# A change to a kernel

A Trainium2 kernel in raw Bass. Each change is traced through the code before it is run; then its result is given, and at the end why.

## The inputs

From the reference program:

~~~python
D_MODEL = 1024
BATCH = 1
SEQ = 128
DEPTH = 2
DEC_BATCH = 1
DEC_SEQ = 512
PAST_LEN = 128
GRID_W = 64
ATTN_WIDTH = 512
N_HEADS = 8
N_KV_HEADS = 2
HEAD_DIM = 64
GQA = N_HEADS // N_KV_HEADS
ROPE_THETA = 10000.0
ROT_PAIRS = HEAD_DIM // 4
Q_BLOCK = 128
SSM_WIDTH = 512
SSM_HEADS = 8
SSM_HEAD_DIM = 64
SSM_GROUPS = 2
SSM_STATE = 64
CONV_W = 5
CHUNK = 128
N_EXPERTS = 16
EC_FACTOR = 2
EXPERT_FF = 1024
EPS = 1e-6
MIX_WIDTH = ATTN_WIDTH + SSM_WIDTH
Q_DIM = N_HEADS * HEAD_DIM
KV_DIM = N_KV_HEADS * HEAD_DIM
BC_DIM = SSM_GROUPS * SSM_STATE
CONV_DIM = SSM_WIDTH + 2 * BC_DIM
IN_DIM = Q_DIM + 2 * KV_DIM + CONV_DIM + SSM_WIDTH + 2 * SSM_HEADS
SPLITS = (Q_DIM, Q_DIM + KV_DIM, Q_DIM + 2 * KV_DIM, Q_DIM + 2 * KV_DIM + CONV_DIM,
          Q_DIM + 2 * KV_DIM + CONV_DIM + SSM_WIDTH)
kernel_name = "hybrid_attn_ssd_ec_diffusion_step"
~~~

The reference program's inputs, by name, type and shape:

~~~text
x_prompt: float32 [1, 128, 1024]
x_sample: float32 [1, 512, 1024]
cache_k: float32 [1, 2, 128, 2, 64]
cache_v: float32 [1, 2, 128, 2, 64]
state_ssm: float32 [1, 2, 2, 8, 64, 64]
c: float32 [1, 1024]
c_ctx: float32 [1024]
norm1: float32 [2, 1024]
norm2: float32 [2, 1024]
ada_w: float32 [2, 1024, 6144]
ada_b: float32 [2, 6144]
w_in: float32 [2, 1024, 2064]
conv_w: float32 [2, 5, 768]
conv_b: float32 [2, 768]
q_norm: float32 [2, 64]
k_norm: float32 [2, 64]
A_log: float32 [2, 2, 8]
dt_bias: float32 [2, 2, 8]
d_skip: float32 [2, 8]
ssm_norm: float32 [2, 512]
w_out: float32 [2, 1024, 1024]
w_router: float32 [2, 1024, 16]
w_gate: float32 [2, 16, 1024, 1024]
w_up: float32 [2, 16, 1024, 1024]
w_down: float32 [2, 16, 1024, 1024]
~~~

## The kernel

This version passes the check below. Parts that the changes do not touch are left out, as marked.

~~~python
from contextlib import ExitStack
import numpy as np
import concourse.bass as bass
from concourse import mybir
F32 = mybir.dt.float32
F32R = mybir.dt.float32r
I32 = mybir.dt.int32
U32 = mybir.dt.uint32
ALU = mybir.AluOpType
ACT = mybir.ActivationFunctionType
AX = mybir.AxisListType
P = 128
D = 1024
KD = D // P
LAYERS = 2
CTX, LAT = 128, 512
TOK = CTX + LAT
NT = TOK // P
HD = 64
HEADS, KVH = 8, 2
GQ = HEADS // KVH
UN = 1 + GQ * LAT // P
XBC = 768
NC_ = XBC // P
CONV_W = 5
IN_DIM = 2064
# ... lines 27 to 30 left out
GRP = 32
CROW = 32
PAD = 3 * GRP
MAIN = 768
REST = 256
# ... lines 36 to 42 left out
CL = CW + LAT
XL = CL + 4
def conv_cols(t):
    a = 0 if t == 0 else CW + (t - 1) * P
    return slice(a, a + P)
def build(nc, x_prompt, x_sample, cache_k, cache_v, state, vrows, bparams, rope, ada_w, w_in, w_out,
          w_router, w_exp, x_res, new_k, new_v, new_h):
    ctx = ExitStack()
    with ctx:
        def sb(name, shape, dt=F32):
            return ctx.enter_context(nc.sbuf_tensor(name, shape, dt))
        xn_dram = nc.dram_tensor("normed_rows", (TOK, D), F32, kind="Internal").ap()
        arena = sb("arena", [P, KD * IN_DIM + KD * D])
        RA = sb("RA", [P, NT * D])
        ident = sb("ident", [P, P])
# ... lines 58 to 64 stand in the diff
        bp = sb("bp", [P, BCOLS])
        mod = sb("mod", [P, 48, 2])
        amp1 = sb("amp1", [P, KD, 2])
# ... lines 68 to 70 left out
        dt_ = sb("dt_", [P, NT, 16])
        adt = sb("adt", [P, NT, 16])
        dte = sb("dte", [P, NT, 16])
        dts = sb("dts", [P, NT, 16])
        negA = sb("negA", [P, 16])
        cs = sb("cs", [P, 4, NT, 8])
        ncs = sb("ncs", [P, 2, NT, 8])
        ecs = sb("ecs", [P, 2, NT, 8])
        wend = sb("wend", [P, 2, NT, 8])
        etot = sb("etot", [P, 2, NT, 8])
        cds = sb("cds", [P, 3, 2, GQ])
        ckv = sb("ckv", [P, 2, P])
        hst = sb("hst", [P, 2, 2, P])
# ... lines 84 to 100 left out
        def tb(name, shape):
            return trunk.enter_context(nc.sbuf_tensor(name, shape, F32))
        RB = tb("RB", [P, KD * TOK])
        RC = tb("RC", [P, NT * D])
        RD = tb("RD", [P, NT * 256])
        RE = tb("RE", [P, NC_ * XL])
        RF = tb("RF", [P, NC_ * CL])
# ... lines 108 to 110 left out
        PS = ctx.enter_context(nc.psum_tensor("PS", [P, 8 * 512], F32))
        def bank(b, n=512):
            return PS[:, b * 512:b * 512 + n]
        x_t = RA[:, :].rearrange("p (t d) -> p t d", t=NT)
        cat = x_t
        hT = RB[:, :].rearrange("p (j s) -> p j s", j=KD)
# ... lines 117 to 121 left out
        cv = RF[:, :].rearrange("p (c s) -> p c s", c=NC_)
        tokx = RE[:, 0:NT * 640].rearrange("p (t c) -> p t c", t=NT)
        qT = RE[:, 0:GQ * TOK].rearrange("p (m s) -> p m s", m=GQ)
        kT = RE[:, GQ * TOK:GQ * TOK + 768]
# ... lines 126 to 130 left out
        hctx = RF[:, 2048:2560].rearrange("p (r c) -> p r c", r=2)
        probs = RF[:, 0:2560].rearrange("p (i g c) -> p i g c", i=2, g=KVH)
        o_sb = RF[:, 2560:3072]
# ... lines 134 to 143 stand in the diff
        ys = RA[0:SLOT, D:2 * D]
        hid = RA[:, 2 * D:2 * D + MAIN]
        g2r = RA[0:SLOT, 3 * D:4 * D]
# ... lines 147 to 152 left out
        class Signal:
            def __init__(self, name, per, unit=1, primed=False):
                self.sem = ctx.enter_context(nc.semaphore(name))
                self.per, self.unit = per, unit
                self.one = int(primed)
                if primed:
                    primes.append(self.sem)
            def at(self, l, n):
                return l * (self.per * self.unit) + (n * self.unit + self.one)
        class Chain:
# ... lines 163 to 167 left out
            def link(self, ins):
                self.n += 1
                ins.then_inc(self.sem, 1)
                self.eng.wait_ge(self.sem, self.rnd * self.per + self.n)
# ... lines 172 to 174 left out
        pool_consts = ctx.enter_context(nc.semaphore("pool_consts"))
# ... lines 176 to 220 left out
        S_ps = Signal("S_ps", 4)
        h_rdy = Signal("h_rdy", 4)
        hf_ps = Signal("hf_ps", 1)
# ... lines 224 to 236 stand in the diff
        qs_rdy = Signal("qs_rdy", 6)
        hsu_rdy = Signal("hsu_rdy", 1)
        hrs_rdy = Signal("hrs_rdy", 1)
# ... lines 240 to 249 left out
        rinv_rdy = Signal("rinv_rdy", GQ + 1)
        o_ps = Signal("o_ps", GQ + 1)
        o_cp = Signal("o_cp", GQ + 1)
        r_ps = Signal("r_ps", GQ + 1)
        o_ev = Signal("o_ev", GQ + 1)
# ... lines 255 to 304 left out
        def _(sp):
# ... lines 306 to 308 left out
            with each_layer(sp) as l:
# ... lines 310 to 312 left out
                sp.dma_start(bp[:, :], row(bparams).to_broadcast([P, BCOLS])).then_inc(vec_in.sem, 16)
# ... lines 314 to 353 left out
                for j in range(6):
                    if j == 0:
                        sp.wait_ge(ip_ps.sem, ip_ps.at(l, 27))
                    elif j == 1:
                        sp.wait_ge(o_ps.sem, o_ps.at(l, GQ + 1))
# ... lines 359 to 372 left out
        def _(pe):
            mm = nc.tensor.matmul
# ... lines 375 to 410 left out
            def hidden(E):
                pe.wait_ge(hm_rdy.sem, 3 * E + 3)
                for j in range(6):
                    o = 2560 + j * P if j < 4 else (6 + j - 4) * 512 + 384
                    last = nc.tensor.transpose(PS[:, o:o + P], hid[:, j * P:(j + 1) * P], ident[:, :])
                last.then_inc(ht_ps.sem, 1)
            def down(E):
                pe.wait_ge(ys_rdy.sem, E + 1)
                pe.wait_ge(hd_rdy.sem, E + 1)
                for k in range(KD):
# ... lines 421 to 423 left out
                    flags = dict(stop=(k == KD - 1), skip_group_check=True)
                    first = k == 0
                    tok = lambda grp: hdT[:, k, GRP * grp:GRP * (grp + 1)]
                    for q in range(3):
                        mm(PS[GRP * q:GRP * (q + 1), 1536:2048], tok(q), w[:, 0:512], start=first, **flags)
                    for grp in range(2):
                        mm(PS[96:P, 1536 + grp * REST:1536 + (grp + 1) * REST], tok(grp), w[:, MAIN:D],
                           start=first and grp == 0, **flags)
                    for q in range(3):
                        mm(PS[GRP * q:GRP * (q + 1), 2048:2304], tok(q), w[:, 512:MAIN], start=first, **flags)
                    last = mm(PS[96:P, 2048:2304], tok(2), w[:, MAIN:D], start=first, **flags)
# ... lines 435 to 441 stand in the diff
                pe.wait_ge(silc_rdy.sem, silc_rdy.at(l, 1))
                last = None
                for c in range(8):
                    i = c % 4
                    pe.wait_ge(ada_in[i].sem, ada_in[i].at(l, c // 4 + 1))
                    for b in range(3):
                        for q in range(4):
                            a = i * 6144 + (4 * b + q) * 512
                            last = mm(PS[32 * q:32 * q + 2, (1 + b) * 512:(2 + b) * 512], silc[:, c, :], arena[:, a:a + 512],
                                      start=(c == 0), stop=(c == 7), skip_group_check=True)
# ... lines 452 to 454 left out
                for b in range(3):
                    for i in range(4):
                        o = (4 + b) * 512 + i * P
                        last = nc.tensor.transpose(PS[:, o:o + P], mrows[:, b, i * P:(i + 1) * P], ident[:, :])
# ... lines 459 to 493 left out
                mm(PS[:, 120:160], ones[:, :], adt[:, :, 8:16], start=True, stop=True).then_inc(cs_ps.sem, 1)
                pe.wait_ge(h0_in.sem, h0_in.at(l, 8))
                for r in range(2):
                    for m in range(2):
                        last = nc.tensor.transpose(PS[:, 512 + (2 * r + m) * P:512 + (2 * r + m + 1) * P],
                                                   hst[:, r, m, :], ident[:, :])
                last.then_inc(h0_ps.sem, 1)
                pe.wait_ge(xs_rdy.sem, xs_rdy.at(l, NC_))
                for t in range(NT):
# ... lines 503 to 505 left out
                    for c in range(5):
                        last = nc.tensor.transpose(PS[:, b * 512 + c * P:b * 512 + (c + 1) * P],
                                                   cv[:, c, conv_cols(t)], ident[:, :])
                    last.then_inc(tok_ps.sem, 1)
                pe.wait_ge(tok_ev.sem, tok_ev.at(l, NT))
                for s in range(4):
                    pe.wait_ge(xw_rdy.sem, xw_rdy.at(l, s + 1))
                    for r, t in ((0, F_STEP[s]), (1, B_STEP[s])):
                        for g in range(2):
                            o = (4 + s) * 512 + r * 256
                            last = mm(PS[g * HD:(g + 1) * HD, o:o + 256], tokx[:, t, 512 + g * HD:512 + (g + 1) * HD],
# ... lines 517 to 566 stand in the diff
                pe.wait_ge(ckv_in.sem, ckv_in.at(l, 2))
                for i in range(6):
                    src = ckv[:, 0, :] if i == 1 else kv_t[:, (0, 0, 1, 2, 3, 4)[i], 0:P]
                    last = nc.tensor.transpose(PS[:, i * P:(i + 1) * P], src, ident[:, :])
                last.then_inc(qkT_ps.sem, 1)
                for t in range(NT):
                    pe.wait_ge(q_rdy.sem, q_rdy.at(l, t + 1))
                    for m in range(GQ):
                        o = (2 + t) * 512 + m * P
                        last = nc.tensor.transpose(PS[:, o:o + P], q_t[:, t, m * P:(m + 1) * P], ident[:, :])
# ... lines 577 to 579 left out
                def qk(u):
                    t, m = unit(u)
                    pe.wait_ge(p_rdy.sem, p_rdy.at(l, 2 * u)) if u else None
                    if u == 0:
                        for m in range(GQ):
# ... lines 585 to 670 left out
                pe.wait_ge(o_ev.sem, o_ev.at(l, GQ + 1))
# ... lines 672 to 739 left out
        def _(act):
            A = nc.scalar.activation
            def squares(l, use, t, src, out):
                if t:
                    act.wait_ge(ss_rdy.sem, ss_rdy.at(l, use * NT + t))
                A(out, src, ACT.Square, accum_out=ss[:, use, t:t + 1]).then_inc(ss_rdy.sem, 1)
# ... lines 746 to 784 left out
            with each_layer(act) as l:
# ... lines 786 to 807 left out
                def conv_silu(c):
                    act.wait_ge(conv_rdy.sem, conv_rdy.at(l, c + 1))
                    A(cv[:, c, :], cv[:, c, :], ACT.Silu).then_inc(xs_rdy.sem, 1)
                for c in range(NC_):
# ... lines 812 to 814 left out
                    A(cv[:, c, :], xin[:, c, 0:CL], ACT.Identity, scale=vp[:, R_CW + c:R_CW + c + 1],
                      bias=vp[:, R_CB + c:R_CB + c + 1]).then_inc(tap0.sem, 1)
# ... lines 817 to 825 left out
                for t in range(NT):
                    b = bank(n % 8)
                    act.wait_ge(ip_ps.sem, ip_ps.at(l, n + 1))
                    A(q_t[:, t, :].rearrange("p (m g d) -> p g m d", m=GQ, g=KVH),
                      b.rearrange("p (g m d) -> p g m d", g=KVH, m=GQ), ACT.Copy).then_inc(ip_ev.sem, 1)
                    n += 1
                for t in range(NT):
                    act.wait_ge(ip_ps.sem, ip_ps.at(l, n + 1))
                    A(z_t[:, t, :], bank(n % 8), ACT.Silu).then_inc(ip_ev.sem, 1)
                    n += 1
                A(negA[:, :], bp[:, B_AL:B_AL + 16], ACT.Exp)
                act.wait_ge(dt_abs.sem, dt_abs.at(l, 1))
                A(dte[:, :, :], dts[:, :, :], ACT.Exp, scale=-1.0).then_inc(dt_e.sem, 1)
                act.wait_ge(cs_rdy.sem, cs_rdy.at(l, 1))
                A(ecs[:, :, :, :], cs[:, 0:2, :, :], ACT.Exp)
                A(etot[:, :, :, :], cs[:, 2:4, :, :], ACT.Exp)
                A(wend[:, :, :, :], wend[:, :, :, :], ACT.Exp).then_inc(cs_e.sem, 1)
                for t in range(NT):
# ... lines 844 to 862 stand in the diff
                        for g in range(2):
                            h = g * GQ + 2 * m
                            dst = new_h[bass.ds(l, 1), r, h:h + 2].rearrange("a h p n -> (a h p) n")
# ... lines 866 to 871 left out
                for t in (3, 4):
                    act.wait_ge(qkT_ps.sem, qkT_ps.at(l, t + 2))
                    A(qT[:, :, t * P:(t + 1) * P], bank(2 + t).rearrange("p (m s) -> p m s", m=GQ), ACT.Copy).then_inc(qkT_act.sem, 1)
                act.wait_ge(qkT_ps.sem, qkT_ps.at(l, 6))
                act.wait_ge(y_done.sem, y_done.at(l, NT))
                act.dma_start(xr, x_res.rearrange("(t p) d -> p t d", p=P)).then_inc(x2_in.sem, 16)
                def unnormed(n):
# ... lines 879 to 881 left out
                    A(o_sb, bank(7), ACT.Copy).then_inc(o_cp.sem, 1)
                for u in range(UN):
# ... lines 884 to 888 left out
                    for g in range(KVH):
# ... lines 890 to 892 left out
                        if u == 0:
                            for m in range(GQ):
                                last = A(probs[:, 0, g, m * P:(m + 1) * P], PS[:, g * 1024 + m * P:g * 1024 + (m + 1) * P], ACT.Exp,
                                         bias=nmax[:, 0, m, g:g + 1], accum_out=psum_[:, 0, m, g:g + 1])
                        else:
                            last = A(probs[:, u % 2, g, :], PS[:, g * 1024:g * 1024 + LAT + P], ACT.Exp,
                                     bias=nmax[:, t, m, g:g + 1], accum_out=psum_[:, t, m, g:g + 1])
# ... lines 900 to 905 left out
                for g in (1, 3):
                    act.wait_ge(tg_ps.sem, tg_ps.at(l, TG_PS[1] + g + 1))
                    A(hT[:, 4 + g, CTX:TOK], bank((4, 5, 6, 0, 1)[g]), ACT.Copy, scale=vp[:, R_SN + g:R_SN + g + 1]).then_inc(tg_act.sem, 1)
# ... lines 909 to 920 left out
                A(aff[:, :, :], aff[:, :, :], ACT.Exp).then_inc(lg_e.sem, 1)
# ... lines 922 to 934 left out
        def _(dve):
# ... lines 936 to 939 left out
            link = chain.link
            def also(sig, ins, l, n):
                ins.then_inc(sig.sem, 1)
                dve.wait_ge(sig.sem, sig.at(l, n))
            def mean_eps(l, use, t, width):
                i = use * NT + t
                dve.wait_ge(ss_rdy.sem, ss_rdy.at(l, i + 1))
                V.tensor_scalar(rs[:, use, t:t + 1], ss[:, use, t:t + 1], 1.0 / width, EPS, ALU.mult, ALU.add).then_inc(u_rdy.sem, 1)
# ... lines 948 to 967 left out
            def column(ch, l, e, i, out, sig):
                ins = V.tensor_scalar(out, col[:, i, bass.ds(e, 1)] if not isinstance(e, int) else col[:, i, e:e + 1],
                                      1.0, None, ALU.mult)
                if sig:
                    ins.then_inc(sig.sem, 1)
            def tokens_in(ch, l, e):
                n = l * (EXP + 1) + e
                dve.wait_ge(xT_ps.sem, n + 1)
                for i, (m, op) in enumerate(((amp2[:, :, :], ALU.mult), (mod[:, 24:32, :], ALU.add))):
                    for st, a, w in ((1, 0, CAP_L), (0, CAP_L, CAP_C)):
# ... lines 978 to 980 left out
                        ins = V.tensor_tensor(out, rows, v, op)
                    if i == 0:
                        ch.link(ins)
                ins.then_inc(xe_rdy.sem, 1)
# ... lines 985 to 991 left out
            def rows_out(l, e, E):
                dve.wait_ge(landed.sem, E + 1)
                column(None, l, e, 1, idx_s[:, :], None)
                V.tensor_scalar(gcur[:, :].unsqueeze(2), gall[:, :, e:e + 1] if isinstance(e, int) else gall[:, :, bass.ds(e, 1)],
# ... lines 996 to 1000 left out
                for g, n in enumerate((GRP, GRP, CAP_C)):
                    o = 1536 + g * REST
                    ins = V.scalar_tensor_tensor(ys[GRP * g:GRP * g + n, MAIN:D], PS[PAD:PAD + n, o:o + REST], gcur[PAD:PAD + n, g:g + 1],
                                                 g2x[0:n, g // 2, :], ALU.mult, ALU.mult)
                ins.then_inc(ys_rdy.sem, 1)
# ... lines 1006 to 1009 left out
            V.memset(mhalf[:, :], -0.5).then_inc(dve_consts, 1)
            V.memset(top[:, :, :], 0.0).then_inc(dve_consts, 1)
            V.memset(gall[:, :, :], 0.0)
# ... lines 1013 to 1019 stand in the diff
                also(vp_rdy, V.tensor_copy(vp[:, :], bank(0, VROWS)), l, 1)
                V.memset(xin[:, :, 0:2], 0.0)
                V.memset(xin[:, :, 2 + CTX:CW + 2], 0.0)
# ... lines 1023 to 1030 left out
                for q in (2, 3):
                    ins = V.tensor_copy(mrows[32 * q:32 * q + 2, :, :], PS[32 * q:32 * q + 2, 512:2048].rearrange("p (b c) -> p b c", b=3))
                ins.then_inc(rows_dve.sem, 1)
                dve.wait_ge(mod_ps.sem, mod_ps.at(l, 1))
                for b in range(3):
                    src = bank(4 + b).rearrange("p (i q c) -> p q i c", i=4, q=4)[:, :, :, 0:2]
                    ins = V.tensor_tensor(mod[:, 16 * b:16 * b + 16, :].rearrange("p (q i) s -> p q i s", q=4), src,
                                          vp[:, 16 * b:16 * b + 16].rearrange("p (q i) -> p q i", q=4).unsqueeze(3).broadcast_to([P, 4, 4, 2]), ALU.add)
# ... lines 1039 to 1044 left out
                for c in range(NC_):
                    dve.wait_ge(tap0.sem, tap0.at(l, c + 1))
                    for w in range(1, CONV_W):
                        r_ = R_CW + w * NC_ + c
                        ins = V.scalar_tensor_tensor(cv[:, c, :], xin[:, c, w:w + CL], vp[:, r_:r_ + 1], cv[:, c, :], ALU.mult, ALU.add)
                        if w < CONV_W - 1:
                            link(ins)
                    ins.then_inc(conv_rdy.sem, 1)
# ... lines 1053 to 1062 left out
                V.tensor_scalar(hs[:, :, :], hs[:, :, :], 1.0 / HD, EPS, ALU.mult, ALU.add).then_inc(hsu_rdy.sem, 1)
                dve.wait_ge(hrs_rdy.sem, hrs_rdy.at(l, 1))
                k4 = kv_t[:, :, 0:P].rearrange("p t (h d) -> p t h d", h=KVH)
                for h in range(KVH):
# ... lines 1067 to 1077 left out
                    ins = V.tensor_tensor(hi, tm[2], tm[3], ALU.add)
                    if h == KVH - 1:
                        ins.then_inc(k_rdy.sem, 1)
                link(V.tensor_scalar(bp[:, B_QN:B_QN + HD], bp[:, B_QN:B_QN + HD], HD ** -0.5, None, ALU.mult))
                for t in range(NT):
# ... lines 1083 to 1092 left out
                    link(V.tensor_tensor(tm[3], lo, si, ALU.mult))
                    V.tensor_tensor(lo, tm[0], tm[1], ALU.subtract)
                    V.tensor_tensor(hi, tm[2], tm[3], ALU.add).then_inc(q_rdy.sem, 1)
                dve.wait_ge(dt_e.sem, dt_e.at(l, 1))
                link(V.tensor_scalar(dts[:, :, :], dte[:, :, :], 2.0, None, ALU.add))
                link(V.reciprocal(dts[:, :, :], dts[:, :, :]))
                link(V.tensor_tensor(dts[:, :, :], dts[:, :, :], dte[:, :, :], ALU.mult))
                link(V.tensor_tensor(dte[:, :, :], dts[:, :, :], dts[:, :, :], ALU.mult))
                link(V.tensor_scalar(dt_[:, :, :], dte[:, :, :], 1.0 / 15, None, ALU.mult))
                for d in (13, 11, 9, 7, 5, 3):
                    link(V.scalar_tensor_tensor(dt_[:, :, :], dt_[:, :, :], 1.0 / d, dte[:, :, :], ALU.add, ALU.mult))
                link(V.scalar_tensor_tensor(dt_[:, :, :], dt_[:, :, :], 1.0, dts[:, :, :], ALU.add, ALU.mult))
                link(V.tensor_scalar(dtr[:, :, :], dtr[:, :, :], 0.0, None, ALU.max))
                link(V.scalar_tensor_tensor(dt_[:, :, :], dt_[:, :, :], 2.0, dtr[:, :, :], ALU.mult, ALU.add))
                V.scalar_tensor_tensor(adt[:, :, :], dt_[:, :, :], -1.0, negA[:, :].unsqueeze(1).broadcast_to([P, NT, 16]),
                                       ALU.mult, ALU.mult).then_inc(a_rdy.sem, 1)
                dve.wait_ge(cs_ps.sem, cs_ps.at(l, 1))
                link(V.tensor_copy(cs[:, :, :, :].rearrange("p a t h -> p (a t h)"), PS[:, 0:160]))
                V.tensor_scalar(ncs[:, :, :, :], cs[:, 0:2, :, :], -1.0, None, ALU.mult)
                V.tensor_tensor(wend[:, :, :, :], cs[:, 2:4, :, :], cs[:, 0:2, :, :], ALU.subtract).then_inc(cs_rdy.sem, 1)
                dve.wait_ge(cs_e.sem, cs_e.at(l, 1))
                for g in range(2):
                    rows = slice(g * HD, (g + 1) * HD)
                    for s in range(1, 4):
                        for r, t in ((0, F_STEP[s]), (1, B_STEP[s])):
                            V.tensor_copy(cds[rows, s - 1, r, :], etot[rows, r, t, g * GQ:(g + 1) * GQ])
# ... lines 1119 to 1122 left out
                link(V.tensor_copy(hprev[:, 0, :, :].rearrange("p r c -> p (r c)"), bank(1)))
                for s in range(4):
                    dve.wait_ge(S_ps.sem, S_ps.at(l, s + 1))
                    if s == 0:
                        V.tensor_copy(hctx.rearrange("p r c -> p (r c)"), bank(4)).then_inc(h_rdy.sem, 1)
                        continue
                    dcy = cds[:, s - 1, :, :].rearrange("p r h -> p (r h)").unsqueeze(2).broadcast_to([P, 8, HD])
                    old = hprev[:, s - 1, :, :].rearrange("p r (h c) -> p (r h) c", c=HD)
# ... lines 1131 to 1174 stand in the diff
                    dve.wait_ge(qkT_ps.sem, qkT_ps.at(l, t + 2))
                    V.tensor_copy(qT[:, :, t * P:(t + 1) * P], bank(2 + t).rearrange("p (m s) -> p m s", m=GQ)).then_inc(qkT_dve.sem, 1)
                def turned(u, g):
# ... lines 1178 to 1181 left out
                    if u == 0:
                        last = V.tensor_copy(pTc[:, g, :], bank(4 + g))
                    else:
                        q_ = slice((t - 1) * P, t * P)
                        last = V.tensor_copy(pT[:, m % 2, g, 0:4, q_], bank(4 + g).rearrange("p (k s) -> p k s", k=4))
# ... lines 1187 to 1189 left out
                def inverse(n):
                    dve.wait_ge(p_rdy.sem, p_rdy.at(l, 2 * (4 * n + 1)))
                    s_ = slice(0, 1) if n == 0 else slice(1, NT)
                    m_ = slice(0, GQ) if n == 0 else slice(n - 1, n)
                    V.reciprocal(rinv[:, s_, m_, :], psum_[:, s_, m_, :]).then_inc(rinv_rdy.sem, 1)
                def attended(n):
# ... lines 1196 to 1198 left out
                    V.tensor_tensor(out, shape(bank(7)), shape(o_sb), ALU.mult).then_inc(o_ev.sem, 1)
                for u in range(UN + 1):
                    if u:
                        turned(u - 1, 0)
                    if u < UN:
                        t, m = unit(u)
                        dve.wait_ge(s_ps.sem, s_ps.at(l, u + 1))
                        for g in range(KVH):
                            if u == 0:
                                ins = V.tensor_reduce(nmax[:, 0, :, g:g + 1], PS[:, g * 1024:g * 1024 + 512].rearrange("p (m s) -> p m s", m=GQ),
                                                      AX.X, ALU.max, negate=True)
                            else:
                                ins = V.tensor_reduce(nmax[:, t, m, g:g + 1], PS[:, g * 1024:g * 1024 + LAT + P], AX.X, ALU.max, negate=True)
                            ins.then_inc(max_rdy.sem, 1)
# ... lines 1213 to 1222 left out
                for g in (0, 2, 4):
                    dve.wait_ge(tg_ps.sem, tg_ps.at(l, TG_PS[1] + g + 1))
                    b = bank((4, 5, 6, 0, 1)[g])
                    if g < 4:
                        ins = V.tensor_scalar(hT[:, 4 + g, CTX:TOK], b, vp[:, R_SN + g:R_SN + g + 1], None, ALU.mult)
                    else:
                        for i in range(4):
                            ins = V.tensor_scalar(hT[:, 4 + i, 0:CTX], b[:, i * P:(i + 1) * P], vp[:, R_SN + i:R_SN + i + 1], None, ALU.mult)
                    ins.then_inc(tg_dve.sem, 1)
# ... lines 1232 to 1234 left out
                def shifted(t):
                    dve.wait_ge(tg_ps.sem, tg_ps.at(l, TG_PS[2] + t + 1))
                    st = min(t, 1)
                    for j in range(4):
                        o = (4 + 2 * (t % 2)) * 512 + j * P
                        ins = V.tensor_scalar(hT[:, j, t * P:(t + 1) * P], PS[:, o:o + P], amp2[:, j, st:st + 1], mod[:, 24 + j, st:st + 1],
                                              ALU.mult, ALU.add)
                    ins.then_inc(tg_dve.sem, 1)
# ... lines 1243 to 1268 left out
                for i in range(CAP_L // 8):
# ... lines 1270 to 1272 left out
                    if i + 1 < CAP_L // 8:
                        ins = V.match_replace(nxt, topv[:, o], cur, -1.0)
# ... lines 1275 to 1281 left out
                for st, rows, a, n in ((1, 0, 0, CAP_L), (0, CROW, CAP_L, CAP_C)):
                    V.tensor_copy(top[0:EXP, 0, a:a + n], topv[rows:rows + EXP, 0:n])
                    ins = V.tensor_scalar(top[0:EXP, 1, a:a + n], topu[rows:rows + EXP, 0:n], float(CTX * st), None, ALU.add)
                ins.then_inc(top_rdy.sem, 1)
# ... lines 1286 to 1310 left out
        def _(pool):
            G = nc.gpsimd
            TT = G.tensor_tensor
            def hold_here(before):
                pool.wait_ge(held.sem, before)
                TT(pgate[:, 0:1], pgate[:, 0:1], pgate[:, 0:1], ALU.add).then_inc(held.sem, 1)
            G.memset(pgate[:, :], 0.0).then_inc(pool_consts, 1)
            G.memset(ident[:, :], 0.0).then_inc(pool_consts, 1)
            pool.wait_ge(pool_consts, 2)
            pool.wait_ge(dve_consts, 4)
            G.affine_select(out=ident[:, :], in_=ident[:, :], compare_op=ALU.not_equal, fill=1.0, base=0,
                            pattern=[[-1, P]], channel_multiplier=1).then_inc(pool_consts, 1)
            G.affine_select(out=upto[:, :], in_=ones[:, :], compare_op=ALU.is_ge, fill=0.0, base=0,
# ... lines 1324 to 1335 stand in the diff
                TT(rs[:, use, t:t + 1], rs[:, use, t:t + 1], mhalf[:, 0:1], ALU.pow).then_inc(rstd_rdy.sem, 1)
            def gather():
                G.indirect_dma_start(out=xg, out_offset=None, in_=xn_dram[:, :],
                                     in_offset=bass.IndirectOffsetOnAxis(ap=idx_g[:, 0:1], axis=0),
                                     ).then_inc(gathered.sem, 16)
            def scatter(E, before):
                pool.wait_ge(ys_rdy.sem, E + 2)
                hold_here(before)
                G.indirect_dma_start(out=x_res[:, :], out_offset=bass.IndirectOffsetOnAxis(ap=idx_s[:, 0:1], axis=0),
                                     in_=ys, in_offset=None, compute_op=ALU.add).then_inc(scattered.sem, 16)
            def land(E):
                pool.wait_ge(scattered.sem, E * 16 + 16)
                pool.wait_ge(landed.sem, E + 1)
                TT(pgate[:, 1:2], pgate[:, 1:2], pgate[:, 1:2], ALU.add).then_inc(landed.sem, 1)
            with each_layer(pool) as l:
                for t in range(NT):
                    root(l, 0, t)
                for t in range(NT):
                    pool.wait_ge(ip_ev.sem, ip_ev.at(l, 18 + t))
                    TT(RA[:, t * 512:(t + 1) * 512], q_t[:, t, :], q_t[:, t, :], ALU.mult).then_inc(qs_rdy.sem, 1)
                TT(RA[:, 2560:3200].rearrange("p (t c) -> p t c", t=NT), kv_t[:, :, 0:P], kv_t[:, :, 0:P], ALU.mult).then_inc(qs_rdy.sem, 1)
                pool.wait_ge(hsu_rdy.sem, hsu_rdy.at(l, 1))
                TT(hs[:, :, :].rearrange("p t h -> p (t h)"), hs[:, :, :].rearrange("p t h -> p (t h)"), mhalf[:, :], ALU.pow).then_inc(hrs_rdy.sem, 1)
                byhead = lambda a: a.rearrange("p (h c) -> p h c", c=HD)
# ... lines 1360 to 1362 left out
                for s in range(4):
                    for r, t in ((0, F_STEP[s]), (1, B_STEP[s])):
                        last = TT(byhead(xw[s][:, r * 512:(r + 1) * 512]), byhead(tokx[:, t, 0:512]),
                                  wend[:, r, t, :].unsqueeze(2).broadcast_to([P, 8, HD]), ALU.mult)
                    last.then_inc(xw_rdy.sem, 1)
# ... lines 1368 to 1376 stand in the diff
                    TT(byhead(xskip[:, t % 2, :]), byhead(tokx[:, t, 0:512]),
                       bp[:, B_SK:B_SK + 8].unsqueeze(2).broadcast_to([P, 8, HD]), ALU.mult).then_inc(skip_rdy.sem, 1)
                for t in range(NT):
# ... lines 1380 to 1398 left out
                    land(E - 1)
                scatter(l * EXP + EXP - 2, held.at(l, 2 * EXP - 1))
                land(l * EXP + EXP - 2)
# ... lines 1402 to 1408 stand in the diff
    ang = np.concatenate([(t // GRID_W).astype(np.float32)[:, None] * inv,
                          (t % GRID_W).astype(np.float32)[:, None] * inv], axis=1)
    tab = np.zeros((TOK, 64), np.float32)
# ... lines 1412 to 1415 left out
def by_pairs(w_out):
    heads = w_out[:, 0:HEADS * HD].reshape(LAYERS, KVH, GQ, HD, D).transpose(0, 2, 1, 3, 4).reshape(LAYERS, HEADS * HD, D)
# ... lines 1418 to 1460 left out
~~~

## The check

Each version is built for the chip and then run in the instruction-level simulator with its race detector on. The run must end, and the outputs must be finite and agree with the reference within bounds. A version can fail by a data race, a semaphore race, a deadlock, NaN or inf, wrong values, a read of memory that it has not written, or a refusal by the build. The simulator fills memory that was never written with NaN and refuses most reads of bytes that still belong to an earlier tile.

## Change 1, to the kernel above

~~~diff
--- before.py
+++ after.py
@@ -58,7 +58,6 @@
         upto = sb("upto", [P, P])
         since = sb("since", [P, P])
         ones = sb("ones", [P, P])
-        bars = sb("bars", [P, 2, P])
         ropes = sb("ropes", [P, NT, HD])
         vr = sb("vr", [P, P])
         vp = sb("vp", [P, VROWS])
@@ -134,10 +133,11 @@
         nmax, psum_, rinv = (RF[:, 3072 + 40 * i:3112 + 40 * i].rearrange("p (t m g) -> p t m g", t=NT, m=GQ) for i in range(3))
         pT = arena[:, 6144:16384].rearrange("p (i g k s) -> p i g k s", i=2, g=KVH, k=NT)
         pTc = arena[:, 5120:6144].rearrange("p (g s) -> p g s", g=KVH)
-        EW = RB[:, 0:2048].rearrange("p (r c) -> p r c", r=2)
-        xdt = RB[:, 2560:3584].rearrange("p (r c) -> p r c", r=2)
+        EW = [a.rearrange("p (r c) -> p r c", r=2) for a in (RB[:, 0:2048], arena[:, 6144:8192])]
+        xdt = [a.rearrange("p (r c) -> p r c", r=2) for a in (RB[:, 2560:3584], arena[:, 8192:9216])]
+        Gm = [arena[:, 9216 + 512 * i:9728 + 512 * i].rearrange("p (r g c) -> p r g c", r=2, g=2) for i in range(2)]
+        ytmp2 = arena[:, 10240:11264].rearrange("p (r c) -> p r c", r=2)
         xskip = RB[:, 3584:4608].rearrange("p (r c) -> p r c", r=2)
-        ytmp = RB[:, 4608:5120]
         sqtmp = RF[:, 2048:2560]
         xw = [RB[:, 0:1024], RB[:, 1024:2048], RB[:, 2560:3584], RB[:, 3584:4608]]
         xg = RA[0:SLOT, 0:D]
@@ -224,13 +224,15 @@
         hf_ev = Signal("hf_ev", 1)
         G_ps = Signal("G_ps", 2 * NT)
         seg_ps = Signal("seg_ps", 2 * NT)
-        m_rdy = Signal("m_rdy", 2 * NT)
+        gm_rdy = Signal("gm_rdy", NT)
         e_rdy = Signal("e_rdy", 2 * NT)
         w_rdy = Signal("w_rdy", 2 * NT)
         xdt_rdy = Signal("xdt_rdy", 2 * NT)
         skip_rdy = Signal("skip_rdy", NT)
         yd_ps = Signal("yd_ps", 2 * NT)
         y_ps = Signal("y_ps", NT - 1)
+        yd_ev = Signal("yd_ev", NT)
+        off_ev = Signal("off_ev", NT - 1)
         y_done = Signal("y_done", NT)
         k_rdy = Signal("k_rdy", 1)
         q_rdy = Signal("q_rdy", NT)
@@ -435,7 +437,7 @@
                     if k % 4 == 3:
                         last.then_inc(dn_used.sem, 1)
             pe.wait_ge(dve_consts, 4)
-            pe.wait_ge(pool_consts, 8)
+            pe.wait_ge(pool_consts, 5)
             with each_layer(pe) as l:
                 pe.wait_ge(vec_in.sem, vec_in.at(l, 2))
                 nc.tensor.transpose(bank(0, VROWS), vr[0:VROWS, :], ident[0:VROWS, 0:VROWS]).then_inc(vec_ps.sem, 1)
@@ -517,50 +519,59 @@
                                       xw[s][:, r * 512 + g * 256:r * 512 + (g + 1) * 256], start=True, stop=True)
                     last.then_inc(S_ps.sem, 1)
                 def scores(t):
+                    if t >= 2:
+                        pe.wait_ge(gm_rdy.sem, gm_rdy.at(l, t - 1))
                     for g in range(2):
                         if t or g:
                             pe.wait_ge(G_ps.sem, G_ps.at(l, 2 * t + g))
-                        mm(PS[:, g * P:(g + 1) * P], cv[g * HD:(g + 1) * HD, 4, conv_cols(t)],
+                        o = (t % 2) * 256 + g * P
+                        mm(PS[:, o:o + P], cv[g * HD:(g + 1) * HD, 4, conv_cols(t)],
                            cv[g * HD:(g + 1) * HD, 5, conv_cols(t)], start=True, stop=True).then_inc(G_ps.sem, 1)
-                def cumulated(t):
-                    for r in range(2):
-                        if t:
-                            pe.wait_ge(m_rdy.sem, m_rdy.at(l, 2 * (t - 1) + r + 1))
-                        for h in range(8):
-                            o = (2 + 2 * r) * 512 + h * P
-                            last = nc.tensor.transpose(PS[:, o:o + P], cs[:, r, t, h:h + 1].to_broadcast([P, P]), ident[:, :])
-                        last.then_inc(seg_ps.sem, 1)
+                def cumulated(t, r):
+                    if t:
+                        pe.wait_ge(e_rdy.sem, e_rdy.at(l, 2 * (t - 1) + r + 1))
+                    for h in range(8):
+                        o = (2 + 2 * r) * 512 + h * P
+                        last = nc.tensor.transpose(PS[:, o:o + P], cs[:, r, t, h:h + 1].to_broadcast([P, P]), ident[:, :])
+                    last.then_inc(seg_ps.sem, 1)
+                cumulated(0, 0)
+                scores(0)
+                pe.wait_ge(h_rdy.sem, h_rdy.at(l, 2))
+                cumulated(0, 1)
+                scores(1)
+                for r in range(2):
+                    cumulated(1, r)
                 pe.wait_ge(h_rdy.sem, h_rdy.at(l, 4))
-                cumulated(0)
-                scores(0)
-                for t in range(NT):
-                    if t + 1 < NT:
-                        cumulated(t + 1)
+                for t in range(NT):
                     if t:
-                        pe.wait_ge(y_done.sem, y_done.at(l, t))
-                    for r in range(2):
-                        pe.wait_ge(w_rdy.sem, w_rdy.at(l, 2 * t + r + 1))
-                        pe.wait_ge(xdt_rdy.sem, xdt_rdy.at(l, 2 * t + r + 1))
-                        for h in range(8):
-                            last = mm(PS[:, 512 + h * HD:512 + (h + 1) * HD], EW[:, r, h * P:(h + 1) * P],
-                                      xdt[:, r, h * HD:(h + 1) * HD], start=(r == 0 and h == 0), stop=(r == 1),
-                                      skip_group_check=True)
-                        last.then_inc(yd_ps.sem, 1)
-                    if t + 1 < NT:
-                        scores(t + 1)
-                    if t:
+                        if t > 1:
+                            pe.wait_ge(off_ev.sem, off_ev.at(l, t - 1))
                         for r, s in ((0, t - 1), (1, 4 - t)):
                             for g in range(2):
                                 last = mm(PS[:, (6 + g) * 512 + r * 256:(6 + g) * 512 + (r + 1) * 256],
                                           cv[g * HD:(g + 1) * HD, 5, conv_cols(t)],
                                           hprev[g * HD:(g + 1) * HD, s, r, :], start=True, stop=True)
                         last.then_inc(y_ps.sem, 1)
+                        pe.wait_ge(yd_ev.sem, yd_ev.at(l, t))
                     else:
                         for r in range(2):
                             for m in range(2):
                                 last = nc.tensor.transpose(PS[:, 3072 + (2 * r + m) * P:3072 + (2 * r + m + 1) * P],
                                                            hctx[:, r, m * P:(m + 1) * P], ident[:, :])
                         last.then_inc(hf_ps.sem, 1)
+                    for r in range(2):
+                        pe.wait_ge(w_rdy.sem, w_rdy.at(l, 2 * t + r + 1))
+                        pe.wait_ge(xdt_rdy.sem, xdt_rdy.at(l, 2 * t + r + 1))
+                        for h in range(8):
+                            last = mm(PS[:, 512 + h * HD:512 + (h + 1) * HD], EW[t % 2][:, r, h * P:(h + 1) * P],
+                                      xdt[t % 2][:, r, h * HD:(h + 1) * HD], start=(r == 0 and h == 0), stop=(r == 1),
+                                      skip_group_check=True)
+                        last.then_inc(yd_ps.sem, 1)
+                    if t + 2 < NT:
+                        scores(t + 2)
+                        for r in range(2):
+                            cumulated(t + 2, r)
+                    if t == 0:
                         pe.wait_ge(hf_ev.sem, hf_ev.at(l, 1))
                 pe.wait_ge(y_done.sem, y_done.at(l, NT))
                 pe.wait_ge(k_rdy.sem, k_rdy.at(l, 1))
@@ -844,19 +855,26 @@
                     act.wait_ge(tok_ps.sem, tok_ps.at(l, t + 1))
                     b = 2 + 2 * (t % 3)
                     A(tokx[:, t, :], PS[:, b * 512:b * 512 + 640], ACT.Copy).then_inc(tok_ev.sem, 1)
+                act.wait_ge(S_ps.sem, S_ps.at(l, 4))
                 for t in range(NT):
                     for r in range(2):
-                        act.wait_ge(m_rdy.sem, m_rdy.at(l, 2 * t + r + 1))
-                        A(EW[:, r, :], EW[:, r, :], ACT.Exp).then_inc(e_rdy.sem, 1)
+                        act.wait_ge(seg_ps.sem, seg_ps.at(l, 2 * t + r + 1))
+                        if t >= 2:
+                            act.wait_ge(yd_ps.sem, yd_ps.at(l, 2 * (t - 2) + r + 1))
+                        for h in range(8):
+                            o = (2 + 2 * r) * 512 + h * P
+                            last = A(EW[t % 2][:, r, h * P:(h + 1) * P], PS[:, o:o + P], ACT.Exp, bias=ncs[:, r, t, h:h + 1])
+                        last.then_inc(e_rdy.sem, 1)
                     if t == 0:
                         act.wait_ge(hf_ps.sem, hf_ps.at(l, 1))
                         act.wait_ge(h0_ps.sem, h0_ps.at(l, 1))
                         A(hst[:, :, :, :].rearrange("p r m c -> p (r m c)"), bank(6), ACT.Copy).then_inc(hf_ev.sem, 1)
-                    if t:
-                        act.wait_ge(y_done.sem, y_done.at(l, t))
-                        squares(l, 1, t - 1, cat[:, t - 1, 512:1024], sqtmp)
-                act.wait_ge(y_done.sem, y_done.at(l, NT))
-                squares(l, 1, NT - 1, cat[:, NT - 1, 512:1024], sqtmp)
+                    if t >= 2:
+                        act.wait_ge(y_done.sem, y_done.at(l, t - 1))
+                        squares(l, 1, t - 2, cat[:, t - 2, 512:1024], sqtmp)
+                for t in (NT - 2, NT - 1):
+                    act.wait_ge(y_done.sem, y_done.at(l, t + 1))
+                    squares(l, 1, t, cat[:, t, 512:1024], sqtmp)
                 act.wait_ge(hf_ev.sem, hf_ev.at(l, 1))
                 for r in range(2):
                     for m in range(2):
@@ -1013,7 +1031,7 @@
             V.memset(col[:, :, EXP:EXP + 2], 0.0).then_inc(dve_consts, 1)
             dve.wait_ge(dve_consts, 4)
             dve.wait_ge(rope_in, 16)
-            dve.wait_ge(pool_consts, 8)
+            dve.wait_ge(pool_consts, 5)
             with each_layer(dve) as l:
                 chain.start(l)
                 dve.wait_ge(vec_ps.sem, vec_ps.at(l, 1))
@@ -1131,44 +1149,44 @@
                     new = hprev[:, s, :, :].rearrange("p r (h c) -> p (r h) c", c=HD)
                     link(V.tensor_tensor(new, old, dcy, ALU.mult))
                     also(h_rdy, V.tensor_tensor(new, new, bank(4 + s).rearrange("p (h c) -> p h c", c=HD), ALU.add), l, s + 1)
-                def exponents(t):
+                def weights(t):
+                    dve.wait_ge(G_ps.sem, G_ps.at(l, 2 * t + 2))
                     for r in range(2):
-                        dve.wait_ge(seg_ps.sem, seg_ps.at(l, 2 * t + r + 1))
-                        if t:
-                            dve.wait_ge(yd_ps.sem, yd_ps.at(l, 2 * (t - 1) + r + 1))
-                        for h in range(8):
-                            o = (2 + 2 * r) * 512 + h * P
-                            ins = V.scalar_tensor_tensor(EW[:, r, h * P:(h + 1) * P], PS[:, o:o + P], ncs[:, r, t, h:h + 1],
-                                                         bars[:, r, :], ALU.add, ALU.min)
-                        ins.then_inc(m_rdy.sem, 1)
-                def weights(t):
+                        G2 = PS[:, (t % 2) * 256:(t % 2) * 256 + 256].rearrange("p (g c) -> p g c", g=2)
+                        ins = V.tensor_tensor(Gm[t % 2][:, r, :, :], G2, (upto, since)[r][:, :].unsqueeze(1).broadcast_to([P, 2, P]), ALU.mult)
+                    also(gm_rdy, ins, l, t + 1)
                     for r in range(2):
                         dve.wait_ge(e_rdy.sem, e_rdy.at(l, 2 * t + r + 1))
                         for g in range(2):
-                            e_ = EW[:, r, g * 512:(g + 1) * 512].rearrange("p (h i) -> p h i", h=GQ)
-                            o = g * P
-                            ins = V.tensor_tensor(e_, e_, PS[:, o:o + P].unsqueeze(1).broadcast_to([P, GQ, P]), ALU.mult)
+                            e_ = EW[t % 2][:, r, g * 512:(g + 1) * 512].rearrange("p (h i) -> p h i", h=GQ)
+                            ins = V.scalar_tensor_tensor(e_, e_, 1.0, Gm[t % 2][:, r, g, :].unsqueeze(1).broadcast_to([P, GQ, P]),
+                                                         ALU.min, ALU.mult)
                         ins.then_inc(w_rdy.sem, 1)
-                dve.wait_ge(S_ps.sem, S_ps.at(l, 4))
-                exponents(0)
-                for t in range(NT):
-                    dve.wait_ge(G_ps.sem, G_ps.at(l, 2 * t + 2))
-                    weights(t)
-                    if t + 1 < NT:
-                        exponents(t + 1)
+                byhead = lambda a: a.rearrange("p (h c) -> p h c", c=HD)
+                def tile_out(t):
                     y = cat[:, t, 512:1024]
-                    byhead = lambda a: a.rearrange("p (h c) -> p h c", c=HD)
-                    dve.wait_ge(yd_ps.sem, yd_ps.at(l, 2 * t + 2))
-                    dve.wait_ge(skip_rdy.sem, skip_rdy.at(l, t + 1))
-                    link(V.tensor_tensor(y, bank(1), xskip[:, t % 2, :], ALU.add))
                     if t:
                         dve.wait_ge(y_ps.sem, y_ps.at(l, t))
                         for r in range(2):
                             off = PS[:, 3072:4096].rearrange("p (g r c) -> p g r c", g=2, r=2)[:, :, r, :].rearrange("p g (h c) -> p g h c", c=HD)
-                            link(V.tensor_tensor(ytmp.rearrange("p (g h c) -> p g h c", g=2, c=HD), off,
-                                                 ecs[:, r, t, :].rearrange("p (g h) -> p g h", g=2).unsqueeze(3).broadcast_to([P, 2, GQ, HD]), ALU.mult))
-                            link(V.tensor_tensor(y, y, ytmp, ALU.add))
+                            ins = V.tensor_tensor(ytmp2[:, r, :].rearrange("p (g h c) -> p g h c", g=2, c=HD), off,
+                                                  ecs[:, r, t, :].rearrange("p (g h) -> p g h", g=2).unsqueeze(3).broadcast_to([P, 2, GQ, HD]), ALU.mult)
+                        also(off_ev, ins, l, t)
+                        link(V.tensor_tensor(ytmp2[:, 0, :], ytmp2[:, 0, :], ytmp2[:, 1, :], ALU.add))
+                        dve.wait_ge(skip_rdy.sem, skip_rdy.at(l, t + 1))
+                        link(V.tensor_tensor(ytmp2[:, 0, :], ytmp2[:, 0, :], xskip[:, t % 2, :], ALU.add))
+                    else:
+                        dve.wait_ge(skip_rdy.sem, skip_rdy.at(l, t + 1))
+                    dve.wait_ge(yd_ps.sem, yd_ps.at(l, 2 * t + 2))
+                    also(yd_ev, V.tensor_tensor(y, bank(1), ytmp2[:, 0, :] if t else xskip[:, 0, :], ALU.add), l, t + 1)
                     V.tensor_tensor(y, y, z_t[:, t, :], ALU.mult).then_inc(y_done.sem, 1)
+                dve.wait_ge(S_ps.sem, S_ps.at(l, 4))
+                weights(0)
+                weights(1)
+                for t in range(NT):
+                    tile_out(t)
+                    if t + 2 < NT:
+                        weights(t + 2)
                 for t in range(NT):
                     mean_eps(l, 1, t, 512)
                 for t in range(3):
@@ -1324,12 +1342,6 @@
                             pattern=[[1, P]], channel_multiplier=-1).then_inc(pool_consts, 1)
             G.affine_select(out=since[:, :], in_=ones[:, :], compare_op=ALU.is_ge, fill=0.0, base=0,
                             pattern=[[-1, P]], channel_multiplier=1).then_inc(pool_consts, 1)
-            G.memset(bars[:, :, :], 0.0).then_inc(pool_consts, 1)
-            pool.wait_ge(pool_consts, 6)
-            for r in range(2):
-                G.affine_select(out=bars[:, r, :], in_=bars[:, r, :], compare_op=ALU.is_ge, fill=-1e30, base=0,
-                                pattern=[[1 - 2 * r, P]], channel_multiplier=2 * r - 1).then_inc(pool_consts, 1)
-            pool.wait_ge(pool_consts, 8)
             def root(l, use, t):
                 i = use * NT + t
                 pool.wait_ge(u_rdy.sem, u_rdy.at(l, i + 1))
@@ -1368,9 +1380,9 @@
                 pool.wait_ge(S_ps.sem, S_ps.at(l, 4))
                 for t in range(NT):
                     for r in range(2):
-                        if t:
-                            pool.wait_ge(yd_ps.sem, yd_ps.at(l, 2 * (t - 1) + r + 1))
-                        TT(byhead(xdt[:, r, :]), byhead(tokx[:, t, 0:512]),
+                        if t >= 2:
+                            pool.wait_ge(yd_ps.sem, yd_ps.at(l, 2 * (t - 2) + r + 1))
+                        TT(byhead(xdt[t % 2][:, r, :]), byhead(tokx[:, t, 0:512]),
                            dt_[:, t, r * 8:(r + 1) * 8].unsqueeze(2).broadcast_to([P, 8, HD]), ALU.mult).then_inc(xdt_rdy.sem, 1)
                     if t >= 2:
                         pool.wait_ge(y_done.sem, y_done.at(l, t - 1))
@@ -1402,7 +1414,7 @@
                 scatter(l * EXP + EXP - 1, held.at(l, 2 * EXP))
                 pool.wait_ge(gathered.sem, gathered.at(l, EXP + 1))
                 land(l * EXP + EXP - 1)
-DVE_LINKS, DVE_FIRST, DVE_LOOP = 105, 2, 1
+DVE_LINKS, DVE_FIRST, DVE_LOOP = 92, 2, 1
 def rope_table():
     t = np.arange(LAT)
     inv = (10000.0 ** (-np.arange(16, dtype=np.float32) / np.float32(16))).astype(np.float32)
~~~

### Trace

1. Hunks in order.
- `bars` is removed.
- `EW`, `xdt` become pairs (RB, arena 6144:9216); new `Gm` (arena 9216:10240) and `ytmp2` (10240:11264); `ytmp` goes.
- `m_rdy` is replaced by `gm_rdy`; `yd_ev`, `off_ev` are added.
- PE waits `pool_consts` 5.
- PE: `scores` alternates halves of bank 0; `cumulated(t, r)` waits `e_rdy`; the loop runs two tiles ahead; banks 0 to 7.
- ACT: Exp now reads banks 2–5 directly with `bias=ncs`; `squares` lags by two.
- DVE waits `pool_consts` 5.
- DVE: `exponents` goes; `weights` masks G into `Gm` and clamps with min 1.0; new `tile_out`.
- Pool: `bars` setup goes, with waits 6 and 8.
- Pool: `xdt[t % 2]`, wait on `yd_ps` two tiles back.
- `DVE_LINKS` 105 to 92.

2. Constants. `pool_consts` increments: pgate, ident memset, ident select, upto, since = 5. It matches, and DVE waits 5 before reading `upto`/`since`. Links, old: 5 + 4·2·2 = 21; new: 4·2 = 8. 105 − 13 = 92, as written. `yd_ev` 5, `off_ev` 4, `gm_rdy` 5 increments fit their `per`.

3. What enters the Exp? Old code: `scalar_tensor_tensor(EW, PS, ncs, bars, ALU.add, ALU.min)`, then Exp. `bars` was 0 in the kept triangle and −1e30 in the other, so the argument was at most 0 everywhere. New code: `A(EW[t % 2][...], PS[:, o:o + P], ACT.Exp, bias=ncs[:, r, t, h:h + 1])`. The transpose of the broadcast column puts cs[i] at (j, i), and `ncs` is −cs[j], so the argument is cs[i] − cs[j] over the full 128×128 square. `adt` = −dt·`negA`, with `negA` = exp(bp[B_AL]) positive and dt a softplus, so `adt` ≤ 0 and `cs` is monotone. In the masked triangle the argument is positive, up to the sum of dt·A over 127 tokens. fp32 exp overflows above about 88.7, which needs a mean dt·A of only 0.7. The input draws are left out. With A between 1 and 16 and dt of a few hundredths to about 1, some of 16 head-directions over 5 tiles and 2 layers can exceed that, and `EW` then holds inf.

4. Does the inf survive? `scalar_tensor_tensor(e_, e_, 1.0, Gm, ALU.min, ALU.mult)`: min(inf, 1.0) = 1.0, times `Gm`, which is G × 0 = 0 in the masked triangle. The product is 0, not NaN. In the kept triangle exp ≤ 1 as before. Mask orientation: `upto` has pattern [[1, P]], multiplier −1, equal to `bars` r=0; `since` equals r=1. Final values are right; the inf exists only between the ACT write and the DVE read, in an operand that DVE reads.

5. Bank 0 shared by halves. `scores(0)` writes columns 0:256 and raises `G_ps` to 2; DVE `weights(0)` then reads `PS[:, 0:256]`. `scores(1)` writes columns 256:512 of the same bank. Its waits are `G_ps` 2 and 3 only; `gm_rdy` is waited for `t >= 2`. The Trainium skill, "PSUM — Partial Sum Buffer", states that different columns of one bank and quadrant still collide when two engines touch it together. Is there another order? DVE program: `also(h_rdy, ..., s + 1)` up to 4, then `weights(0)`, reading at `G_ps` ≥ 2. PE between `scores(0)` and `scores(1)`: `pe.wait_ge(h_rdy..., 2)` and `cumulated(0, 1)`, whose t=0 has no wait. `h_rdy` 2 precedes `weights(0)` on DVE, so it tells PE nothing about that read, and DVE waits on nothing from `scores(1)` until `weights(1)` at `G_ps` 4. The write of `scores(1)` and the read of `weights(0)` on bank 0 are unordered.

6. Later trips of bank 0. `scores(2)` waits `gm_rdy` 1 (read of tile 0) and writes 0:256, while `weights(1)` reads 256:512. `scores(2)` follows the tile-0 matmuls, which waited `w_rdy` 2, the end of `weights(0)`; `weights(1)` comes right after on DVE. Nothing orders them directly; PE also waits `h_rdy` 4, no help. `scores(3)` follows `w_rdy` 4 and `yd_ev` 1; `weights(2)` follows `tile_out(0)` and reads 0:256 while `scores(3)` writes 256:512, waiting only `gm_rdy` 2. `scores(4)` against `weights(3)` is alike. Byte-wise every reuse is ordered by `gm_rdy` t−1; bank-wise none is.

7. Banks 2–5. `cumulated(0, 0)` writes banks 2, 3 after `tok_ev` NT, waited earlier: closed. `cumulated(0, 1)` writes banks 4, 5, read by DVE for s=0 and s=1; `h_rdy` 2 counts both. `cumulated(t, r)` waits `e_rdy` 2(t−1)+r+1, the ACT read of the same banks. The first write of `scores(0)` over `PS[:, 0:160]` follows `xw_rdy`, which depends on `wend` via lines left out.

8. Banks 1, 6, 7. `hctx` transposes into bank 6 follow `h_rdy` 4. t=1 off-matmuls follow `hf_ev` 1 at the end of t=0; t=2..4 wait `off_ev` t−1, raised by the last DVE read. Bank 1: t=0 after `h_rdy` 4 (the `hprev` copy is linked earlier); t≥1 waits `yd_ev` t. The single `start=True` per tile is unchanged.

9. SBUF. `EW[0]` overlays `xw[0..1]`; ACT waits `S_ps` 4 first. Reuse at t≥2 waits `yd_ps` 2(t−2)+r+1. `Gm[t % 2]` rewritten at t+2: its readers raised `w_rdy`, which PE waited before `yd_ps`, waited in `tile_out(t)`. The r=0 `Gm` write carries no increment, and is covered only through the `also` on r=1 of the same queue. `ytmp2` at t+1 follows `also(yd_ev)`. `xskip` reuse waits `y_done` t−1. Arena 6144:11264 overlays weights; the loads at `ip_ps` 27 and later have targets left out.

10. Deadlock. PE `cumulated(1, r)` needs `e_rdy` 1, 2: ACT t=0, needing `seg_ps` 1, 2. ACT then needs `hf_ps`, given after `h_rdy` 4. DVE `weights(1)` needs `e_rdy` 3, 4 from ACT t=1. PE t=0 needs `w_rdy` 2, then `cumulated(2, r)` needs `e_rdy` 4. ACT t=2 needs `yd_ps` 2, then `y_done` 1 from `tile_out(0)`. t=3 `cumulated(3, r)` needs `e_rdy` 6, raised before ACT's `y_done` wait. No cycle; operands are legal (one PSUM input each, SBUF bias).

11. Weighing. Two faults stand. The bank-0 overlap is first possible at `scores(1)` against `weights(0)`, but on disjoint bytes, and in time `scores(1)` likely ends before DVE finishes the recurrence; it counts only if judged by bank. The unclamped Exp of tile 0, r=0, runs on every schedule, before `weights(0)` can finish, and writes inf whenever the chunk decay passes 88.7. The forecast is inf on the way, with the bank conflict second and a pass possible if decays stay small.

Verdict before the run: it produces NaN or inf (chance of passing: 27 in 100).

### Result

The version produced NaN or inf.

~~~text
NonfiniteError: dt.float32@PS_set+1536:[[4096, 128], [1, 128]]_acted has 4230 nonfinite elements, 25.81787109375%
~~~

## Trying a fix

Step 3 found this. `PS_set+1536` is bank 3: r = 0, head 4 of `(2 + 2 * r) * 512 + h * P`. Of its 16384 values 4230, 25.8%, overflow in `ACT.Exp`, before step 4's min. The argument must be bounded before Exp; Relu on ACT does that.

~~~diff
--- before.py
+++ after.py
@@ -226,4 +226,5 @@
         seg_ps = Signal("seg_ps", 2 * NT)
         gm_rdy = Signal("gm_rdy", NT)
+        gap_rdy = Signal("gap_rdy", 2 * NT)
         e_rdy = Signal("e_rdy", 2 * NT)
         w_rdy = Signal("w_rdy", 2 * NT)
@@ -864,6 +865,8 @@
                         for h in range(8):
                             o = (2 + 2 * r) * 512 + h * P
-                            last = A(EW[t % 2][:, r, h * P:(h + 1) * P], PS[:, o:o + P], ACT.Exp, bias=ncs[:, r, t, h:h + 1])
-                        last.then_inc(e_rdy.sem, 1)
+                            last = A(EW[t % 2][:, r, h * P:(h + 1) * P], PS[:, o:o + P], ACT.Relu, scale=-1.0, bias=cs[:, r, t, h:h + 1])
+                        last.then_inc(gap_rdy.sem, 1)
+                        act.wait_ge(gap_rdy.sem, gap_rdy.at(l, 2 * t + r + 1))
+                        A(EW[t % 2][:, r, :], EW[t % 2][:, r, :], ACT.Exp, scale=-1.0).then_inc(e_rdy.sem, 1)
                     if t == 0:
                         act.wait_ge(hf_ps.sem, hf_ps.at(l, 1))
~~~

Relu gives max(cs[j] − cs[i], 0), and Exp with scale −1 stays in [0, 1]; masked entries become 1 and `Gm` zeroes them. `cs` is already ordered by `cs_rdy`, and `gap_rdy` rises ten times a layer, ordering ACT against itself. One more semaphore and an added Exp pass over `EW` for each t and r are the new cost. The bank-0 sharing of step 5, on disjoint bytes, and the arena overlays behind left-out loads remain the main risks. Chance of passing: 77 in 100.

The patched version failed with a data race.

~~~text
PsumBankConflict: PSUM bank conflict (core 0): PE WRITE(PS) and the earlier DVE READ(PS) both use PSUM bank 0, partitions 0-31, and nothing orders them: the earlier instruction is DVE instruction #172 and engine PE is only synchronized with DVE instructions through #166. Two engines may not access one 2048-byte PSUM bank within the same 32-partition quadrant at the same time, reads included and whether or not their bytes overlap (here partitions 0-127 on DVE and 0-127 on PE): the bank is one single-ported RAM per partition and the hardware does not arbitrate. On trn2 the NEFF runs to completion and NRT reports TRAINIUM_NC_ERROR_TYPE_PSUM_COLLISION (NRT_EXEC_COMPLETED_WITH_ERR, code 1004), a colliding read can return corrupted data and a colliding Activation or DVE write is mostly dropped; measured for every pairing of a PE write, an Activation read or write and a DVE read or write in one block, clean across quadrants and across banks. Order the two with a semaphore wait, or put them on different banks. (neuron-cc's scheduler fences such pairs, in a pass concourse does not run; Tile s
~~~

### A second try, on top of the first

The non-finite values are gone; the first try cured that fault, which had hidden the bank clash of step 5. DVE READ #172 is likely the second `Gm` product of `weights(0)`: six instructions after the add that raises `h_rdy` to 2, presumably #166. The PE write is then that of `scores(1)`, behind `h_rdy` 2 but no `gm_rdy`. The change split bank 0 into halves and guarded only byte reuse, with `gm_rdy` t − 1 from t = 2. Step 6 lists the same gap for `scores(2)`, `scores(3)` and `scores(4)`. Each `scores(t)` has to follow the previous tile's bank read, so it needs `gm_rdy` t for every t > 0. All eight banks are in use here, so a wait is the direct cure; both `Gm` buffers and the lookahead stay.

~~~diff
--- before.py
+++ after.py
@@ -521,6 +521,6 @@
                     last.then_inc(S_ps.sem, 1)
                 def scores(t):
-                    if t >= 2:
-                        pe.wait_ge(gm_rdy.sem, gm_rdy.at(l, t - 1))
+                    if t:
+                        pe.wait_ge(gm_rdy.sem, gm_rdy.at(l, t))
                     for g in range(2):
                         if t or g:
~~~

`weights(t - 1)` raises `gm_rdy` to t after both reads of bank 0, and before its own waits on `e_rdy`; the next read waits for `G_ps` of `scores(t)`, so writes and reads alternate. No cycle appears: `gm_rdy` 2 needs only tile 0 weights, 3 and 4 need `tile_out(0)` and `tile_out(1)`, whose matmuls precede `scores(3)` and `scores(4)` on PE. Banks 1 to 7 recount clean; left-out arena loads remain the risk. Chance of passing: 84 in 100.

The patched version passed the check.

The passing run confirms the `Relu` clamp and the bank-0 order together; it was not run on a chip. The two patches together cure both faults. The second gives up the overlap of `scores(t)` with the reads of `weights(t - 1)` and the first adds an Exp pass; `cumulated` still waits for `e_rdy` where `gap_rdy` would do. "`gm_rdy` 2 needs only tile 0 weights" is false: `weights(1)` also waits for `G_ps` 4.

## Why change 1 failed

A nonfinite activation result (`_acted`) stops the run before the later `min` with 1.0 executes; this rule comes from the first message. Before the change, `ALU.min` with `bars` held the argument at or below 0 before Exp.

Whether the later clamp would absorb the overflow on a chip is open: it was not run there. The Trainium skill, "ScalarE: Activation LUTs", says that exp overflows far positive.

The second fault's rule is that of the Trainium skill, "PSUM — Partial Sum Buffer", and the check applies it: two engines on one bank and quadrant need an order even on disjoint bytes. In the earlier kernel `scores(t + 1)` came after tile t's matmuls, which waited for `w_rdy`, raised after the last read of bank 0 by `weights(t)`. The change moved `scores` ahead of that wait.

The trace in hindsight. Step 3 decided the first result: the positive argument in the masked triangle, with 88.7 / 127 ≈ 0.70. It rested on a guess about the unprinted input draws; the result settles that the decay overflows, in head 4 of r=0. It also settles step 4's doubt: the inf counts at the ACT write, although `min` follows.

Step 5 holds as well: once the inf was gone, the run stopped on bank 0. That settles the condition in step 11, since the check judges by bank and by order, whatever the likely timing. The later tiles in step 6 had no failing run of their own.

Steps 7 and 9 rested partly on left-out lines; the patched version passed with those lines as they are.

To carry over. When a change fuses a bias into an Exp or moves a mask or clamp from before the Exp to after it, work out the sign and largest size of the argument over the masked elements too. The check stops on an inf in the activation result even where a later `min` would remove it. When a change splits a PSUM bank into column halves to run ahead, order the engines by bank and 32-partition quadrant, not by bytes.
